# A change to a kernel

A Trainium2 kernel in Tile. Each change is traced through the code before it is run; then its result is given, and at the end why.

## The inputs

From the reference program:

~~~python
D_MODEL = 2048
BATCH = 1
SEQ = 256
DEPTH = 2
DEC_BATCH = 8
DEC_SEQ = 1
PAST_LEN = 2048
PAGE_SIZE = 128
N_MIXERS = 2
N_CONV_LAYERS = (DEPTH + 1) // N_MIXERS
N_HGRN_LAYERS = DEPTH // N_MIXERS
D_CONV = D_MODEL
CONV_WIDTH = 31
HGRN_EXPAND = 128
HGRN_HEADS = D_MODEL // HGRN_EXPAND
HGRN_DK = HGRN_EXPAND
HGRN_DV = D_MODEL // HGRN_HEADS
CHUNK = 64
D_FF = 5632
FFN_WIDTH = 3
EPS = 1e-6
kernel_name = "hybrid_conformer_hgrn2_convffn_step"
_drawn_inputs = setup_inputs
def setup_inputs(seed: int = 0) -> dict:
    key = jax.random.key(seed)
    ks = jax.random.split(key, 32)
    def nrm(k, shape, scale):
        return jax.random.normal(k, shape, dtype=jnp.float32) * scale
    D = D_MODEL
    return {
        'x_prompt': nrm(ks[0], (BATCH, SEQ, D), 1.0),
        'x_sample': nrm(ks[1], (DEC_BATCH, DEC_SEQ, D), 1.0),
        'state_conv': nrm(ks[2], (N_CONV_LAYERS, DEC_BATCH, CONV_WIDTH - 1, D_CONV), 0.5),
        'state_hgrn': nrm(ks[3], (N_HGRN_LAYERS, DEC_BATCH, HGRN_HEADS, HGRN_DK, HGRN_DV), 0.3),
        'state_ffn': nrm(ks[4], (DEPTH, DEC_BATCH, FFN_WIDTH - 1, 2 * D_FF), 1.0),
        'norm_mix': 1.0 + nrm(ks[5], (DEPTH, D), 0.02),
        'norm_ffn': 1.0 + nrm(ks[6], (DEPTH, D), 0.02),
        'norm_final': 1.0 + nrm(ks[7], (D,), 0.02),
        'conv_w_pw1': nrm(ks[8], (N_CONV_LAYERS, D, 2 * D_CONV), D ** -0.5),
        'conv_b_pw1': nrm(ks[9], (N_CONV_LAYERS, 2 * D_CONV), 0.02),
        'conv_w_dw': nrm(ks[10], (N_CONV_LAYERS, CONV_WIDTH, D_CONV), CONV_WIDTH ** -0.5),
        'conv_b_dw': nrm(ks[11], (N_CONV_LAYERS, D_CONV), 0.02),
        'conv_ln_g': 1.0 + nrm(ks[12], (N_CONV_LAYERS, D_CONV), 0.02),
        'conv_ln_b': nrm(ks[13], (N_CONV_LAYERS, D_CONV), 0.02),
        'conv_w_pw2': nrm(ks[14], (N_CONV_LAYERS, D_CONV, D), D_CONV ** -0.5),
        'conv_b_pw2': nrm(ks[15], (N_CONV_LAYERS, D), 0.02),
        'hgrn_w_q': nrm(ks[16], (N_HGRN_LAYERS, D, HGRN_HEADS * HGRN_DK), D ** -0.5),
        'hgrn_w_f': nrm(ks[17], (N_HGRN_LAYERS, D, HGRN_HEADS * HGRN_DK), D ** -0.5),
        'hgrn_w_i': nrm(ks[18], (N_HGRN_LAYERS, D, HGRN_HEADS * HGRN_DV), D ** -0.5),
        'hgrn_w_g': nrm(ks[19], (N_HGRN_LAYERS, D, D), D ** -0.5),
        'hgrn_w_o': nrm(ks[20], (N_HGRN_LAYERS, D, D), D ** -0.5),
        'hgrn_lb_raw': nrm(ks[21], (N_HGRN_LAYERS, HGRN_HEADS * HGRN_DK), 1.0),
        'hgrn_norm_g': 1.0 + nrm(ks[22], (N_HGRN_LAYERS, D), 0.02),
        'ffn_w_up': nrm(ks[23], (DEPTH, D, 2 * D_FF), D ** -0.5),
        'ffn_w_dw': nrm(ks[24], (DEPTH, FFN_WIDTH, 2 * D_FF), FFN_WIDTH ** -0.5),
        'ffn_b_dw': nrm(ks[25], (DEPTH, 2 * D_FF), 0.02),
        'ffn_w_down': nrm(ks[26], (DEPTH, D_FF, D), D_FF ** -0.5),
    }
def setup_inputs(seed=0):
    import zlib
    import numpy as np
    out = dict(_drawn_inputs(seed))
    spreads = {}
    factors = {'norm_final': 7.904,
     'conv_ln_g': 3.535,
     'conv_ln_b': 3.67,
     'hgrn_norm_g': 22.235,
     'ffn_b_dw': 2.981,
     'norm_ffn': 2.761,
     'conv_b_pw2': 4.614}
    for name, (base, spread) in spreads.items():
        noise = np.random.default_rng([zlib.crc32(name.encode()), seed]).standard_normal(out[name].shape)
        drawn = base * np.exp(spread * noise) if base else spread * noise
        out[name] = __import__('jax').numpy.asarray(drawn.astype(out[name].dtype))
    for name, factor in factors.items():
        out[name] = (out[name] * factor).astype(out[name].dtype)
    return out
~~~

## The kernel

This version passes the check below. Parts that the changes do not touch are left out, as marked.

~~~python
from contextlib import ExitStack
from itertools import zip_longest
import concourse.bass as bass
import concourse.tile as tile
from concourse import mybir
from concourse._compat import with_exitstack
F32 = mybir.dt.float32
F32R = mybir.dt.float32r
I32 = mybir.dt.int32
AF = mybir.ActivationFunctionType
ALU = mybir.AluOpType
AX = mybir.AxisListType
PSUM = bass.MemoryType.PSUM
DRAM = bass.MemoryType.DRAM
P = 128
D = 2048
KT = D // P
SEQ = 256
NB = 8
T = SEQ + NB
CW = 31
HEADS = 16
DFF = 5632
FT = DFF // P
CHUNKS = 4
FC = FT // CHUNKS
EPS = 1e-6
LV = [0, 1, 2, 4, 8, 16, 32]
_FIELDS = [
# ... lines 30 to 33 left out
COL, NPAR = {}, 0
for _n, _w in _FIELDS:
    COL[_n] = NPAR
    NPAR += _w
SPLIT = {KT + i for i in range(5, KT)} | {6, 8, 10, 12}
NATIVE = {("pw1", n) for n in range(2 * KT) if n not in SPLIT} | {("pw2", 0), ("pw2", 1), ("ho", 0)}
AHEAD = 2
LOADS = 4
TAPS, TAPS_NEXT, TAPS_LAST = (8, 18, CW), (12, 24, CW), (7, 13, 19)
FAR_PE = TAPS_LAST[2]
B = 32
NL = len(LV) - 1
GATE_AFTER = (3, 4, 6, 7, 9, 10, 12, 13, 15)
HGRN, _g = [], 0
for _h in range(HEADS):
    HGRN += [("hf", _h), ("hq", _h), ("hi", _h)]
    if _h in GATE_AFTER:
        HGRN.append(("hg", _g))
        _g += 1
HGRN += [("hg", _h) for _h in range(_g, HEADS)]
@with_exitstack
def kernel_body(ctx: ExitStack, tc: tile.TileContext, a: dict):
    nc = tc.nc
    vec, act, pe, pool = nc.vector, nc.scalar, nc.tensor, nc.gpsimd
    ctx.enter_context(tc.manual_schedule(engines={mybir.EngineType.PE, mybir.EngineType.Activation, mybir.EngineType.DVE, mybir.EngineType.Pool}))
    cp = ctx.enter_context(tc.tile_pool(name="cp", bufs=1))
    sp = ctx.enter_context(tc.tile_pool(name="sp", bufs=1))
    wp = ctx.enter_context(tc.tile_pool(name="wp", bufs=3))
    ps = None
    def bank(name):
        return ps.tile([P, 512], F32, tag="pt", name=name)
    def stat_bank(name):
        return bank(name) if conv else ps.tile([P, 512], F32, tag="st", name=name, bufs=1)
    xall = cp.tile([P, KT, T], F32, tag="x", name="x")
    x = [xall[:, k, :] for k in range(KT)]
    par = cp.tile([P, NPAR], F32, tag="par", name="par")
    cst = cp.tile([P, P + len(LV) * 64], F32, tag="cst", name="cst")
    ones = cp.tile([P, P], F32, tag="ones", name="ones")
    vec.memset(ones, 1.0)
    near = COL["w_dw"]
    nc.sync.dma_start(par[:, :near], a["par"][:, :near])
    ident = cst[:, :P]
    def pcol(name, i):
        c = COL[name] + i
        return par[:, c : c + 1]
    order = []
    for i in range(KT):
        order += [("pw1", KT + i), ("pw1", i)]
    order += [("pw2", i) for i in range(KT)]
    def ffn_order(layer):
        ups = [[(f"up{layer}", j) for f in range(c * FC, c * FC + FC) for j in (f, FT + f)] for c in range(CHUNKS)]
        dns = [[(f"dn{layer}", c * KT + n) for n in range(KT)] for c in range(CHUNKS)]
        seq = ups[0]
        for c in range(1, CHUNKS):
            seq = seq + ups[c] + dns[c - 1]
        return seq + dns[-1]
# ... lines 90 to 93 left out
    raw, parts = {}, {}
    cnt = dict(load=0, hi=0, lo=0, use=0)
    def depth(key):
        return FC if key[0].startswith("dn") else KT
    def load(between=None):
        if cnt["load"] < len(order):
            key = order[cnt["load"]]
            w = wp.tile([P, KT, P], F32, tag="w", name=f"w_{key[0]}_{key[1]}")
            src = a[key[0]][key[1]].rearrange("p (k m) -> p k m", m=P)
            if between is None:
                nc.sync.dma_start(w[:, : depth(key), :], src)
            else:
                for k in range(0, KT, 4):
                    between(k)
                    nc.sync.dma_start(w[:, k : k + 4, :], src[:, k : k + 4, :])
            raw[key] = w
            cnt["load"] += 1
    def split_hi():
        if cnt["hi"] < len(order):
            key = order[cnt["hi"]]
            cnt["hi"] += 1
            if key in NATIVE:
                parts[key] = (raw.pop(key), None)
                return
            kk = depth(key)
            wh = wp.tile([P, KT, P], F32R, tag="wh", name=f"wh_{key[0]}_{key[1]}")
            act.copy(wh[:, :kk, :], raw[key][:, :kk, :])
            parts[key] = (wh, None)
    def split_lo():
        if cnt["lo"] < len(order):
            key = order[cnt["lo"]]
            cnt["lo"] += 1
            if key in NATIVE:
                return
            kk = depth(key)
            wl = wp.tile([P, KT, P], F32R, tag="wl", name=f"wl_{key[0]}_{key[1]}")
            wh = parts[key][0]
            vec.tensor_tensor(out=wl[:, :kk, :], in0=raw.pop(key)[:, :kk, :], in1=wh.bitcast(F32)[:, :kk, :], op=ALU.subtract)
            parts[key] = (wh, wl)
    def upto(what, fn, i):
        while cnt[what] < min(i, len(order)):
            fn()
    todo = [([], [], []) for _ in range(12)]
    def later(slots, fn, last=False, first=False):
        todo[slots][0 if first else 2 if last else 1].append(fn)
    def turn():
        todo.append(([], [], []))
        return todo.pop(0)
    def flush():
        for _ in range(len(todo)):
            for fns in turn():
                for fn in fns:
                    fn()
    def step(pt, ww, k, last, rhs, full):
        wh, wl = ww
        if wl is None:
            pe.matmul(pt[:, :T], wh[:, k, :], full[k], start=(k == 0), stop=last)
            return
        rh, rl = rhs[k]
        pe.matmul(pt[:, :T], wh[:, k, :], rh, start=(k == 0), stop=False)
        pe.matmul(pt[:, :T], wh[:, k, :], rl, start=False, stop=False)
        pe.matmul(pt[:, :T], wl[:, k, :], rh, start=False, stop=last)
    def slot(keys, rhs, full=None, ahead=AHEAD):
        upto("hi", split_hi, cnt["use"] + len(keys))
        upto("lo", split_lo, cnt["use"] + len(keys))
        pts = []
        for key in keys:
            assert order[cnt["use"]] == key, (order[cnt["use"]], key)
            cnt["use"] += 1
            pts.append((bank(f"p_{key[0]}_{key[1]}"), parts.pop(key)))
        upto("load", load, cnt["use"] - 1 + LOADS)
        for k in range(depth(keys[0])):
            for pt, ww in pts:
                step(pt, ww, k, k == depth(keys[0]) - 1, rhs, full)
        begin, early, late = turn()
        for fn in begin:
            fn()
        upto("hi", split_hi, cnt["use"] + ahead)
        for fn in early:
            fn()
        upto("lo", split_lo, cnt["use"] + ahead)
        for fn in late:
            fn()
        return [pt for pt, _ in pts]
    def rsqrt_steps(y, v, t):
        yi = y.bitcast(I32)
        yield vec.tensor_scalar(out=yi, in0=v.bitcast(I32), scalar1=1, scalar2=None, op0=ALU.arith_shift_right)
        yield vec.tensor_scalar(out=yi, in0=yi, scalar1=-1.0, scalar2=float(0x5F3759DF), op0=ALU.mult, op1=ALU.add)
        for _ in range(3):
            yield vec.tensor_tensor(out=t, in0=v, in1=y, op=ALU.mult)
            yield vec.scalar_tensor_tensor(out=t, in0=t, scalar=-0.5, in1=y, op0=ALU.mult, op1=ALU.mult)
            yield vec.scalar_tensor_tensor(out=y, in0=t, scalar=1.5, in1=y, op0=ALU.add, op1=ALU.mult)
    def rsqrt(y, v, t):
        for _ in rsqrt_steps(y, v, t):
            pass
    class Stats:
        def __init__(self, name, apart=False):
            self.name, self.n, self.apart = name, 0, apart
            self.y = sp.tile([P, T], F32, tag="rstd", name=f"rstd_{name}", bufs=2)
        def square(self, src):
            sq = sp.tile([P, T], F32, tag="sq", name=f"sq_{self.name}_{self.n}", bufs=3)
            act.activation(sq, src, AF.Square)
            return sq
        def add(self, sq):
            self.last = sq
            if self.n == KT - 1 and self.apart:
                return
            if self.n == 0:
                self.acc = sp.tile([P, T], F32, tag="acc", name=f"acc_{self.name}")
                self.first = sq
            else:
                vec.tensor_tensor(out=self.acc, in0=self.first if self.n == 1 else self.acc, in1=sq, op=ALU.add)
            self.n += 1
        def finish(self, pt=None):
            if pt is None:
                pt = stat_bank(f"st_{self.name}")
                pe.matmul(pt[:, :T], ones, self.acc, start=True, stop=True)
            v = sp.tile([P, T], F32, tag="nv", name=f"nv_{self.name}")
            t = sp.tile([P, T], F32, tag="nt", name=f"nt_{self.name}")
            vec.tensor_scalar(out=v, in0=pt[:, :T], scalar1=1.0 / D, scalar2=EPS, op0=ALU.mult, op1=ALU.add)
            rsqrt(self.y, v, t)
    def high(k, src, name, scale=None, h=None):
        if h is None:
            h = sp.tile([P, T], F32R, tag=f"h{k}", name=f"h_{name}_{k}")
        if scale is None:
            act.copy(h, src)
        else:
            act.activation(h, src, AF.Identity, scale=scale)
        return h
    def low(k, src, h, name, scale=None, lo=None):
        if lo is None:
            lo = sp.tile([P, T], F32R, tag=f"l{k}", name=f"l_{name}_{k}")
        if scale is None:
            vec.tensor_tensor(out=lo, in0=src, in1=h.bitcast(F32), op=ALU.subtract)
        else:
            vec.scalar_tensor_tensor(out=lo, in0=src, scalar=scale, in1=h.bitcast(F32), op0=ALU.mult, op1=ALU.subtract)
        return h, lo
    def residual(n, pt, st, hl, name, scale, bias=None):
        hold = {}
        def add():
            if bias is None:
                vec.tensor_tensor(out=x[n], in0=x[n], in1=pt[:, :T], op=ALU.add)
            else:
                vec.scalar_tensor_tensor(out=x[n], in0=pt[:, :T], scalar=bias, in1=x[n], op0=ALU.add, op1=ALU.add)
            if st is not None:
                hold["sq"] = st.square(x[n])
            if hl is not None:
                hl.append(high(n, x[n], name, scale(n)))
            elif st is not None:
                act.activation(x[n], x[n], AF.Identity, scale=pcol("norm_final", n))
        def rest():
            if hl is not None:
                hl[n] = low(n, x[n], hl[n], name, scale(n))
            if st is not None:
                st.add(hold["sq"])
        later(0, add)
        later(0, rest, last=True)
    lb = cp.tile([P, KT], F32, tag="lb", name="lb")
    lbc = cp.tile([P, KT], F32, tag="lbc", name="lbc")
    def lower_bounds():
        r = par[:, COL["lb_raw"] : COL["lb_raw"] + KT].unsqueeze(2)
        e = cp.tile([P, KT, 1], F32, tag="e", name="e")
        vec.tensor_reduce(out=lb, in_=r, axis=AX.X, op=ALU.max)
        vec.tensor_tensor(out=e, in0=r, in1=lb.unsqueeze(2), op=ALU.subtract)
        act.activation(e, e, AF.Exp)
        vec.tensor_reduce(out=lb, in_=e, axis=AX.X, op=ALU.add)
        vec.reciprocal(lb, lb)
        vec.tensor_tensor(out=e, in0=e, in1=lb.unsqueeze(2), op=ALU.mult)
        vec.tensor_tensor(out=lb, in0=e[:, :, 0], in1=e[:, :, 0], op=ALU.subtract)
        vec.tensor_scalar(out=lbc, in0=lb, scalar1=-1.0, scalar2=1.0, op0=ALU.mult, op1=ALU.add)
    with ExitStack() as ph:
        gp = ph.enter_context(tc.tile_pool(name="gp", bufs=1))
        ps = ph.enter_context(tc.tile_pool(name="ps_conv", bufs=3, space=PSUM))
        conv = True
        cstate = gp.tile([P, KT, CW - 1, NB], F32, tag="cstate", name="cstate")
        lower_bounds()
        load(lambda k: nc.sync.dma_start(xall[:, k : k + 4, :], a["x"][:, k : k + 4, :]))
        upto("load", load, 2)
        nc.sync.dma_start(par[:, near:], a["par"][:, near:])
        upto("load", load, 3)
        nc.sync.dma_start(cstate, a["cs"])
        st = Stats("mix0")
        xr = []
        for k in range(KT):
            sq = st.square(x[k])
            t = sp.tile([P, T], F32, tag=f"h{k}", name=f"xr{k}")
            vec.tensor_scalar(out=t, in0=x[k], scalar1=pcol("norm_mix", k), scalar2=None, op0=ALU.mult)
            st.add(sq)
            xr.append(t)
        csum = gp.tile([P, KT, NB], F32, tag="csum", name="csum")
        ulast = gp.tile([P, KT, CW - 1 + NB], F32, tag="ulast", name="ulast")
        wall = par[:, COL["w_dw"] : COL["w_dw"] + KT * CW].rearrange("p (k j) -> p k j", j=CW)
        def conv_state():
            vec.tensor_tensor(out=cstate, in0=cstate, in1=wall[:, :, : CW - 1].unsqueeze(3).to_broadcast((P, KT, CW - 1, NB)),
                              op=ALU.mult)
            vec.tensor_reduce(out=csum, in_=cstate.rearrange("p k j b -> p k b j"), axis=AX.X, op=ALU.add)
        NM = 3
        c, m = [], {}
        def square(i):
            sq = m["sq", i] = sp.tile([P, T], F32, tag="sq", name=f"sq_ln_{i}", bufs=3)
            act.activation(sq, c[i], AF.Square)
        def summed(i):
            sq = m.pop(("sq", i))
            if i == 0:
                both = ps.tile([P, 2, SEQ], F32, tag="dq", name="dq", bufs=1)
                for r, z in enumerate("dq"):
                    m[z] = both[:, r, :], gp.tile([P, NB], F32, tag=z + "sum", name=z + "sum")
                    pool.memset(m[z][1], 0.0)
            for z, t in zip("dq", (c[i], sq)):
                own, tail = m[z]
                if i == 0:
                    vec.tensor_copy(own, t[:, :SEQ])
                else:
                    vec.tensor_tensor(out=own, in0=own, in1=t[:, :SEQ], op=ALU.add)
                pool.tensor_tensor(out=tail, in0=tail, in1=t[:, SEQ:], op=ALU.add)
        def sigmoid(i, pg):
            sg = m["sg", i] = gp.tile([P, T], F32, tag="sg", name=f"sg{i}", bufs=2)
            if i == 0:
                vec.tensor_tensor(out=sg, in0=pg[:, :T], in1=st.y, op=ALU.mult)
                pg = sg
            act.activation(sg, pg[:, :T], AF.Sigmoid, bias=pcol("b_pw1", KT + i))
        def glu(i, pa):
            sg = m.pop(("sg", i))
            u = gp.tile([P, T], F32, tag="u", name=f"u{i}", bufs=3)
            if i == 0:
                vec.tensor_tensor(out=u, in0=pa[:, :T], in1=st.y, op=ALU.mult)
                pa = u
            vec.scalar_tensor_tensor(out=u, in0=pa[:, :T], scalar=pcol("b_pw1", i), in1=sg, op0=ALU.add, op1=ALU.mult)
            m[i] = u
        def weight(i, d):
            return pcol("w_dw", i * CW + CW - 1 - d)
        def tap(i, dst, d, first):
            vec.scalar_tensor_tensor(out=dst[:, d - first : SEQ - first], in0=m[i][:, : SEQ - d], scalar=weight(i, d),
                                     in1=dst[:, d - first : SEQ - first], op0=ALU.mult, op1=ALU.add)
        def begin_sums(i):
            u, last = m[i], i == KT - 1
            odd_from, top, end = TAPS_LAST if last else TAPS_NEXT if i == KT - 2 else TAPS
            even = m["even", i] = ps.tile([P, 512], F32, tag="even", name=f"even{i}", bufs=2)[:, :T]
            odd = m["odd", i] = ps.tile([P, 512], F32, tag="odd", name=f"odd{i}", bufs=2)[:, odd_from:SEQ]
            act.activation(even, u, AF.Identity, scale=weight(i, 0), bias=pcol("b_dw", i))
            act.activation(odd, u[:, : SEQ - odd_from], AF.Identity, scale=weight(i, odd_from))
            ci = gp.tile([P, T], F32, tag=f"c{i}", name=f"c{i}")
            c.append(ci)
            m["products", i] = list(range(top, end))
            near = [d for d in range(1, odd_from)], [d for d in range(odd_from + 1, top)]
            m["taps", i] = [t for pair in zip_longest(*near) for t in ((even, pair[0], 0), (odd, pair[1], odd_from)) if t[1]]
        def open_far(i):
            far = m["far", i] = gp.tile([P, SEQ], F32, tag="far", name=f"far{i}", bufs=2)
            if i < NM:
                pool.memset(far, 0.0)
            else:
                act.mul(far, m["m0"][:, :SEQ], -1.0)
        def keep_last(i):
            act.copy(ulast[:, i, :], m[i][:, SEQ - CW + 1 :])
        def products(i, n):
            for d in m["products", i][:n]:
                z = gp.tile([P, SEQ - TAPS_LAST[1]], F32, tag="z", name=f"z{i}_{d}", bufs=6)[:, : SEQ - d]
                act.activation(z, m[i][:, : SEQ - d], AF.Identity, scale=weight(i, d))
                far = m["far", i][:, d:]
                pool.tensor_tensor(out=far, in0=far, in1=z, op=ALU.add)
            m["products", i] = m["products", i][n:]
        def taps(i, n):
            for t in m["taps", i][:n]:
                tap(i, *t)
            m["taps", i] = m["taps", i][n:]
        def end_sums(i):
            assert not m.pop(("taps", i)) and not m.pop(("products", i))
            even, odd, far = m.pop(("even", i)), m.pop(("odd", i)), m.pop(("far", i))
            near = SEQ - odd.shape[-1]
            vec.tensor_tensor(out=c[i][:, :SEQ], in0=even[:, :SEQ], in1=far, op=ALU.add)
            vec.tensor_tensor(out=c[i][:, SEQ:], in0=even[:, SEQ:], in1=csum[:, i, :], op=ALU.add)
            vec.tensor_tensor(out=c[i][:, near:SEQ], in0=odd, in1=c[i][:, near:SEQ], op=ALU.add)
            if i == KT - 1:
                vec.tensor_tensor(out=c[i][:, FAR_PE:SEQ], in0=m["pt"][:, FAR_PE:SEQ], in1=c[i][:, FAR_PE:SEQ], op=ALU.add)
        diag = {}
        def diagonals():
            free = gp.tile([P, CW - FAR_PE, P], F32, tag="cstate", name="diag")
            for d in range(FAR_PE, CW):
                diag[d] = free[:, d - FAR_PE, :]
                act.activation(diag[d], ident, AF.Identity, scale=weight(KT - 1, d))
        def diagonal_taps():
            u = m[KT - 1]
            pt = m["pt"] = bank("p_taps")
            for d in range(FAR_PE, CW):
                pe.matmul(pt[:, d:SEQ], diag[d], u[:, : SEQ - d], start=(d == FAR_PE), stop=(d == CW - 1))
        def centre():
            pm = bank("pm0")
            pe.matmul(pm[:, :T], ones, c[0], start=True, stop=True)
            m["m0"] = gp.tile([P, T], F32, tag="m0", name="m0")
            act.mul(m["m0"], pm[:, :T], 1.0 / P)
            later_tiles = csum[:, NM:, :]
            vec.tensor_tensor(out=later_tiles, in0=later_tiles, in1=m["m0"][:, SEQ:].unsqueeze(1).to_broadcast((P, KT - NM, NB)), op=ALU.subtract)
        def catch_up(j):
            vec.tensor_tensor(out=c[j], in0=c[j], in1=m["m0"], op=ALU.subtract)
            square(j)
        def collected():
            for z in "dq":
                own = gp.tile([P, T], F32, tag=z + "all", name=z + "all")
                act.copy(own[:, :SEQ], m[z][0])
                act.copy(own[:, SEQ:], m[z][1])
                m[z] = own
        xg = []
        def normalise():
            st.finish()
            for k in range(KT):
                g = gp.tile([P, T], F32, tag=f"xg{k}", name=f"xg{k}")
                vec.tensor_tensor(out=g, in0=xr[k], in1=st.y, op=ALU.mult)
                xg.append(g)
        xhl = []
        def high_parts(half):
            xhl.extend(high(k, xg[k], "xg") for k in range(half * KT // 2, (half + 1) * KT // 2))
        def low_parts(half):
            for k in range(half * KT // 2, (half + 1) * KT // 2):
                xhl[k] = low(k, xg[k], xhl[k], "xg")
        later(0, normalise, last=True)
        later(2, conv_state, last=True)
        for half in range(2):
            later(5 + half, lambda half=half: high_parts(half), last=True)
            later(7 + half, lambda half=half: low_parts(half), last=True)
        for i in range(KT):
            first = i == 0
            if i == 1:
                nc.sync.dma_start(cst, a["cst"])
                nc.sync.dma_start(a["o_conv_old"], a["cs"][:, :, 1:, :])
            pg, = slot([("pw1", KT + i)], xhl, xr if first else xg)
            later(0, lambda i=i, pg=pg: sigmoid(i, pg), first=True)
            pa, = slot([("pw1", i)], xhl, xr if first else xg, ahead=AHEAD if i < KT - 1 else 0)
            later(0, lambda i=i, pa=pa: (glu(i, pa), begin_sums(i)), first=True)
            if i >= NM + 2:
                later(0, lambda i=i: summed(i - 1 if i == KT - 1 else i - 2), first=True)
            if i == KT - 1:
                later(0, diagonal_taps)
                later(0, lambda i=i: (products(i, CW), taps(i, CW), collected(), keep_last(i), end_sums(i), square(i)), last=True)
                continue
            if i < NM:
# ... lines 429 to 431 left out
            later(0, lambda i=i: (products(i, 7), taps(i, 8)))
            later(1, lambda i=i: (products(i, CW if i == KT - 2 else 4), keep_last(i), taps(i, CW)))
            if i > 0:
                later(1, lambda i=i: end_sums(i - 1))
            if i > NM:
                later(1, lambda i=i: square(i - 1), last=True)
            if i == KT - 2:
                later(1, lambda i=i: (end_sums(i), square(i), summed(i - 1)), last=True)
            if i == NM - 1:
                later(1, centre, last=True)
# ... lines 442 to 449 left out
        flush()
        nc.sync.dma_start(a["o_conv_new"], ulast)
        upto("load", load, cnt["use"] + 3)
        mu = gp.tile([P, T], F32, tag="m0", name="mu")
        var = sp.tile([P, T], F32, tag="nv", name="var")
        tmp = sp.tile([P, T], F32, tag="nt", name="tmp")
        rl = sp.tile([P, T], F32, tag="rstd", name="rstd_ln", bufs=2)
        p1 = bank("p_mu")
        p2 = bank("p_var")
        for pt, own, last in (p1, m["d"], c[-1]), (p2, m["q"], m["sq", KT - 1]):
            pe.matmul(pt[:, :T], ones, own, start=True, stop=False)
            pe.matmul(pt[:, :T], ones, last, start=False, stop=True)
        act.activation(tmp, p1[:, :T], AF.Square, scale=1.0 / D)
        act.mul(mu, p1[:, :T], 1.0 / D)
        vec.scalar_tensor_tensor(out=var, in0=p2[:, :T], scalar=1.0 / D, in1=tmp, op0=ALU.mult, op1=ALU.subtract)
        vec.tensor_scalar(out=var, in0=var, scalar1=EPS, scalar2=None, op0=ALU.add)
        upto("hi", split_hi, cnt["use"] + 3)
        halves = [tuple(z[:, lo : lo + T // 2] for z in (rl, var, tmp)) for lo in (0, T // 2)]
        for _ in zip(*[rsqrt_steps(*z) for z in halves]):
            pass
        hl = []
        lows = gp.tile([P, KT, T], F32R, tag="cstate", name="lows")
        for i in range(KT):
            vec.tensor_tensor(out=c[i], in0=c[i], in1=mu, op=ALU.subtract)
            vec.tensor_tensor(out=c[i], in0=c[i], in1=rl, op=ALU.mult)
            act.activation(c[i], c[i], AF.Silu, scale=pcol("ln_g", i), bias=pcol("ln_b", i))
            hl.append(high(i, c[i], "ln", h=gp.tile([P, T], F32R, tag=f"xg{i}", name=f"h_ln_{i}")))
            if i == KT // 2:
                upto("lo", split_lo, cnt["use"] + 3)
        def lowers():
            for i in range(KT):
                hl[i] = low(i, c[i], hl[i], "ln", lo=lows[:, i, :])
        later(0, lowers)
        st = Stats("ffn0")
        nxt = []
        for g in [[0, 1]] + [[n] for n in range(2, KT)]:
            pts = slot([("pw2", n) for n in g], hl, c)
            for n, pt in zip(g, pts):
                residual(n, pt, st, nxt, "ffn0", lambda k: pcol("norm_ffn", k), pcol("b_pw2", n))
        flush()
        hl = nxt
    ps = ctx.enter_context(tc.tile_pool(name="ps", bufs=6, space=PSUM))
    conv = False
    def conv_ffn(layer, hl, rs, scale):
        rstd = rs.y
        with ExitStack() as ph:
            fp = ph.enter_context(tc.tile_pool(name="fp", bufs=2))
            f1 = ph.enter_context(tc.tile_pool(name="f1", bufs=1))
            old = [f1.tile([P, 2 * FT, NB], F32, tag=f"old{r}", name=f"old{layer}_{r}") for r in range(2)]
            pre = f1.tile([P, 2 * FT, NB], F32, tag="pre", name=f"pre{layer}")
            new = f1.tile([P, 2 * FT, 2 + NB], F32, tag="new", name=f"new{layer}")
            wv = par[:, COL["ffn_w"] + layer * 2 * FT * 3 : COL["ffn_w"] + (layer + 1) * 2 * FT * 3].rearrange(
                "p (j r) -> p j r", r=3)
            for r in range(2):
                nc.sync.dma_start(old[r], a["fs"][layer, r])
            nc.sync.dma_start(a["o_ffn_old"][layer], old[1])
            def state():
                vec.tensor_tensor(out=pre, in0=old[0], in1=wv[:, :, 0:1].to_broadcast((P, 2 * FT, NB)), op=ALU.mult)
                vec.tensor_tensor(out=old[0], in0=old[1], in1=wv[:, :, 1:2].to_broadcast((P, 2 * FT, NB)), op=ALU.mult)
                vec.tensor_tensor(out=pre, in0=pre, in1=old[0], op=ALU.add)
            later(0, rs.finish, last=True)
            later(0, state, last=True)
            def half(j, which):
                pt, = slot([(f"up{layer}", j)], hl)
                h = fp.tile([P, T], F32, tag="h" + which, name=f"H{layer}_{j}")
                cc = fp.tile([P, T], F32, tag="c" + which, name=f"C{layer}_{j}")
                def evac():
                    vec.tensor_tensor(out=h, in0=pt[:, :T], in1=rstd, op=ALU.mult)
                    act.activation(cc, h, AF.Identity, scale=wv[:, j, 2:3], bias=pcol("ffn_b", layer * 2 * FT + j))
                    act.copy(new[:, j, :], h[:, SEQ - 2 :])
                def conv():
                    for d in (1, 2):
                        vec.scalar_tensor_tensor(out=cc[:, d:SEQ], in0=h[:, : SEQ - d], scalar=wv[:, j, 2 - d : 3 - d],
                                                 in1=cc[:, d:SEQ], op0=ALU.mult, op1=ALU.add)
                    vec.tensor_tensor(out=cc[:, SEQ:], in0=cc[:, SEQ:], in1=pre[:, j, :], op=ALU.add)
# ... lines 525 to 527 left out
            def up(f):
                gh = fp.tile([P, T], F32R, tag="gh", name=f"gh{layer}_{f}", bufs=2 * FC)
                gl = fp.tile([P, T], F32R, tag="gl", name=f"gl{layer}_{f}", bufs=2 * FC)
                cg = half(f, "g")
                later(1, lambda: act.activation(cg, cg, AF.Silu))
                cu = half(FT + f, "u")
                def gate():
                    vec.tensor_tensor(out=cu, in0=cg, in1=cu, op=ALU.mult)
                    act.copy(gh, cu)
                later(1, gate)
                later(1, lambda: vec.tensor_tensor(out=gl, in0=cu, in1=gh.bitcast(F32), op=ALU.subtract), last=True)
                return gh, gl
            st = Stats(f"after{layer}", apart=scale is None)
            nxt = None if scale is None else []
            def down(ch, g):
                end = ch == CHUNKS - 1
                for n in range(KT):
                    pt, = slot([(f"dn{layer}", ch * KT + n)], g)
                    residual(n, pt, st if end else None, nxt if end else None, f"after{layer}", scale)
# ... lines 547 to 557 left out
    hl, st = conv_ffn(0, hl, st, lambda k: pcol("norm_mix", KT + k))
    with ExitStack() as ph:
        hp = ph.enter_context(tc.tile_pool(name="hp", bufs=2))
        h1 = ph.enter_context(tc.tile_pool(name="h1", bufs=1))
        dp = ph.enter_context(tc.tile_pool(name="dp", bufs=2, space=DRAM))
        rstd = st.y
        later(0, st.finish, last=True)
# ... lines 565 to 568 left out
        AT = [h1.tile([P, 2, P], F32, tag=f"AT{i}", name=f"AT{i}") for i in range(2)]
        for t in AT:
            vec.memset(t, 0.0)
        gss = h1.tile([P, HEADS, NB], F32, tag="gss", name="gss")
        NG = P // 32
        alone = []
        def windows():
            for tag in ("acc", "nv"):
                z = sp.tile([P, T], F32, tag=tag, name=f"alone_{tag}")
                vec.memset(z, 0.0)
                alone.append(z)
            m["pos"] = ps.tile([P, 512], F32, tag="st", name="pos", bufs=1)
        o2 = h1.tile([P, HEADS, T], F32, tag="o2", name="o2")
        G = {}
        for i in range(8):
            g = G[1 << i] = h1.tile([P, 2, P >> i, 2], F32, tag=f"G{1 << i}", name=f"G{1 << i}")
            vec.memset(g, 1.0)
        def gated_by(b):
            at = G[b][:, 0, 0, 1:]
            n = SEQ // (2 * b)
            return bass.AP(at.tensor, at.offset, [at.ap[0], [2, n], [2 * n - 1, 2]])
        heads = [dict() for _ in range(HEADS)]
        def normal(pt, tag, name):
            z = hp.tile([P, T], F32, tag=tag, name=name)
            vec.tensor_tensor(out=z, in0=pt[:, :T], in1=rstd, op=ALU.mult)
            return z
        def forget(h, pt):
            d = heads[h]
            d["sm"] = hp.tile([P, NB, P], F32, tag="sm", name=f"sm{h}")
            nc.sync.dma_start(d["sm"], a["hs"][h].rearrange("p (b v) -> p b v", b=NB))
            z = normal(pt, "z", f"zf{h}")
            d["qk"] = hp.tile([P, 3, T], F32, tag="qk", name=f"qk{h}")
            k = d["qk"][:, 2, :]
            fs = d["fs"] = hp.tile([P, NB], F32, tag="fs", name=f"fs{h}")
# ... lines 603 to 608 left out
        def query(h, pt):
            d = heads[h]
            z = d["zq"] = normal(pt, "z", f"zq{h}")
            act.activation(d["qk"][:, 0, :], z, AF.Sigmoid)
        def doubling(h, lo, hi):
# ... lines 614 to 621 left out
            R = d["R"]
            b = lo
            while b < hi:
                n = SEQ // (2 * b)
                g = G[b]
                if 2 * b < SEQ:
                    vec.tensor_tensor(out=gated_by(2 * b), in0=g[:, 0, :, 1].rearrange("p (n s) -> p n s", s=2),
                                      in1=g[:, 1, :, 0].rearrange("p (n s) -> p n s", s=2), op=ALU.mult)
                    R[2 * b] = h1.tile([P, 2, T], F32, tag=f"R{2 * b}", name=f"R{2 * b}_{h}")
# ... lines 631 to 633 left out
                else:
                    K = d["K"] = h1.tile([P, P], F32, tag="K", name=f"K_{h}")
                    vec.tensor_scalar(out=K, in0=R[b][:, 1, :b], scalar1=g[:, 1, 0, 0:1], scalar2=None, op0=ALU.mult)
                b *= 2
        def value(h, pt):
            d = heads[h]
            v = d["v"] = hp.tile([P, T], F32, tag="v", name=f"v{h}")
            act.copy(v, pt[:, :T])
        def flip(h):
            d = heads[h]
            v = d["v"]
            pv = d["pv"] = bank(f"pv{h}")
            for i in range(2):
                pe.transpose(pv[:, i * P : (i + 1) * P], v[:, i * P : (i + 1) * P], ident)
            pe.transpose(pv[:NB, 2 * P : 3 * P], v[:, SEQ:], ident)
        rtok = h1.tile([P, 3], F32, tag="rtok", name="rtok")
        def turned():
            pr = bank("p_rtok")
            for i in range(2):
                pe.transpose(pr[:, i * P : (i + 1) * P], rstd[:, i * P : (i + 1) * P], ident)
            pe.transpose(pr[:NB, 2 * P : 3 * P], rstd[:, SEQ:], ident)
            act.copy(rtok[:, :2], pr[:, : 2 * P].rearrange("p (i t) -> p i t", i=2)[:, :, 0])
            act.copy(rtok[:NB, 2:3], pr[:NB, 2 * P : 2 * P + 1])
        def rows(h):
            d = heads[h]
            pv = d.pop("pv")
            vs = hp.tile([NB, P], F32, tag="vs", name=f"vs{h}", bufs=1)
            act.activation(vs, pv[:NB, 2 * P : 3 * P], AF.Identity, scale=rtok[:NB, 2:3])
            V = d["V"] = hp.tile([P, 2, P], F32, tag="V", name=f"V{h}", bufs=1)
            for i in range(2):
                act.activation(V[:, i, :], pv[:, i * P : (i + 1) * P], AF.Identity, scale=rtok[:, i : i + 1])
            vd = dp.tile([NB, P], F32, tag="vd", name=f"vd{h}")
            nc.sync.dma_start(vd, vs)
            vb = d["vb"] = hp.tile([P, NB, P], F32, tag="vb", name=f"vb{h}", bufs=1)
            nc.sync.dma_start(vb, vd.rearrange("b v -> (b v)").partition_broadcast(P).rearrange("p (b v) -> p b v", b=NB))
        def scores(h):
            d = heads[h]
            R, qk, K = d["R"], d["qk"], d["K"]
            pl = d["pl"] = ps.tile([P, 2, NL, B], F32, tag="pl", name=f"pl{h}", bufs=1)
# ... lines 673 to 692 left out
        def select(h):
            d = heads[h]
            pa, pl, W = d.pop("pa"), d.pop("pl"), AT[h % 2]
            Kt = d["Kt"] = hp.tile([P, 2, P], F32, tag="Kt", name=f"Kt{h}", bufs=1)
# ... lines 697 to 699 left out
            A1 = d["A1"] = hp.tile([P, P], F32, tag="A1", name=f"A1_{h}", bufs=1)
# ... lines 701 to 704 left out
            wd = heads[h]["wd"] = hp.tile([P, 2, B], F32, tag="wd", name=f"wd{h}", bufs=1)
            vec.tensor_reduce(out=wd, in_=pl.rearrange("p o l t -> p o t l"), axis=AX.X, op=ALU.add)
        def place(h):
            for r in range(0, P, B):
                act.copy(AT[h % 2][r : r + B, :, r : r + B], heads[h]["wd"][r : r + B])
        def decay(h):
            d = heads[h]
            fs, sm = d["fs"], d["sm"]
            d["ks"] = hp.tile([P, NB], F32, tag="ks", name=f"ks{h}")
            act.copy(d["ks"], d["qk"][:, 2, SEQ:])
            act.copy(alone[h % 2][:, HEADS - 1 : 32 * NB : 32], d["qk"][:, 0, SEQ:])
            for b in range(NB):
                act.activation(sm[:, b, :], sm[:, b, :], AF.Identity, scale=fs[:, b : b + 1])
        def sample_state(h):
            d = heads[h]
            k, sm, vb = d["ks"], d["sm"], d["vb"]
            for b in range(NB):
                yield vec.scalar_tensor_tensor(out=sm[:, b, :], in0=vb[:, b, :], scalar=k[:, b : b + 1], in1=sm[:, b, :],
                                               op0=ALU.mult, op1=ALU.add)
            nc.sync.dma_start(a["o_hs"][h].rearrange("p (b v) -> p b v", b=NB), sm)
        def outputs(h):
            d = heads[h]
            Kt, V, A1, W = d["Kt"], d["V"], d["A1"], AT[h % 2]
            po = d["po"] = bank(f"po{h}")
            pe.matmul(po[:, 2 * P : 3 * P], Kt[:, 0, :], V[:, 0, :], start=True, stop=False)
            pe.matmul(po[:, 2 * P : 3 * P], Kt[:, 1, :], V[:, 1, :], start=False, stop=True)
            pe.matmul(po[:, P : 2 * P], A1, V[:, 0, :], start=True, stop=False)
            pe.matmul(po[:, P : 2 * P], W[:, 1, :], V[:, 1, :], start=False, stop=True)
            pe.matmul(po[:, :P], W[:, 0, :], V[:, 0, :], start=True, stop=True)
        def sample_outputs(h):
            sm, z, pos = heads[h]["sm"], alone[h % 2], m["pos"]
            for j in range(NB // NG):
                for g in range(NG):
                    b = NG * j + g
                    w = HEADS - 1 + 32 * b - (HEADS * j + h)
                    pe.matmul(pos[32 * g : 32 * g + 32, :P], z[:, w : w + 32], sm[:, b, :],
                              start=(h == j == 0), stop=(h == HEADS - 1 and j == NB // NG - 1))
        def squares(h):
            d = heads[h]
            po = d["po"]
            junk = hp.tile([P, P], F32, tag="junk", name=f"junk{h}", bufs=1)
            ss = d["ss"] = hp.tile([P, 2], F32, tag="ss", name=f"ss{h}")
            for i in range(2):
                act.activation(junk, po[:, i * P : (i + 1) * P], AF.Square, accum_out=ss[:, i : i + 1])
            So = hp.tile([P, P], F32, tag="So", name=f"So{h}")
            act.copy(So, po[:, 2 * P : 3 * P])
            nc.sync.dma_start(a["o_hp"][h], So)
        def head_norm(h):
            d = heads[h]
            ss = d["ss"]
            tt = hp.tile([P, 2], F32, tag="tt", name=f"tt{h}")
            d["rr"] = hp.tile([P, 2], F32, tag="rr", name=f"rr{h}")
            vec.tensor_scalar(out=ss, in0=ss, scalar1=1.0 / P, scalar2=EPS, op0=ALU.mult, op1=ALU.add)
            yield from rsqrt_steps(d["rr"], ss, tt)
        def sample_state_and_norm(h):
            for _ in zip_longest(sample_state(h), head_norm(h)):
                pass
        def normed(h):
            d = heads[h]
            po, rr = d.pop("po"), d["rr"]
            on = d["on"] = hp.tile([P, 2, P], F32, tag="on", name=f"on{h}", bufs=1)
            for i in range(2):
                act.activation(on[:, i, :], po[:, i * P : (i + 1) * P], AF.Identity, scale=rr[:, i : i + 1])
        def flop(h):
            d = heads[h]
            on = d["on"]
            pt = d["pot"] = bank(f"pot{h}")
            for i in range(2):
                pe.transpose(pt[:, i * P : (i + 1) * P], on[:, i, :], ident)
        def columns(h):
            act.copy(o2[:, h, :SEQ], heads[h].pop("pot")[:, :SEQ])
            heads[h]["done"] = True
        def gates(h, pt):
            z = heads[h]["zg"] = normal(pt, "z", f"zg{h}")
            s = heads[h]["gs"] = hp.tile([P, T], F32, tag="gsig", name=f"gsig{h}", bufs=2)
            act.activation(s, z, AF.Sigmoid)
        def gated(h):
            assert heads[h]["done"]
            z, s = heads[h]["zg"], heads[h]["gs"]
            vec.scalar_tensor_tensor(out=s, in0=z, scalar=pcol("hgrn_g", h), in1=s, op0=ALU.mult, op1=ALU.mult)
            heads[h]["gated"] = True
            vec.tensor_copy(gss[:, h, :], s[:, SEQ:])
            vec.tensor_tensor(out=o2[:, h, :SEQ], in0=o2[:, h, :SEQ], in1=s[:, :SEQ], op=ALU.mult)
        def sample_rows():
            m["rows"] = hp.tile([P, P], F32, tag="on", name="sample_rows", bufs=1)
            act.copy(m["rows"], m["pos"][:, :P])
        def sample_columns():
            m["pc"] = bank("p_sc")
            pe.transpose(m["pc"][:, :P], m["rows"], ident)
        def sample_squares():
            m["sq"] = hp.tile([P, P], F32, tag="ssq", name="sample_sq", bufs=1)
            act.activation(m["sq"], m["pc"][:, :P], AF.Square)
        def sample_sum():
            m["ps"] = bank("p_so")
            pe.matmul(m["ps"][:, :P], ones, m["sq"], start=True, stop=True)
        def sample_norm():
            two = hp.tile([P, 2, P], F32, tag="V", name="sample_two", bufs=1)
            r, v = two[:, 0, :], two[:, 1, :]
            vec.tensor_scalar(out=v, in0=m["ps"][:, :P], scalar1=1.0 / P, scalar2=EPS, op0=ALU.mult, op1=ALU.add)
            rsqrt(r, v, m["sq"])
            turn = lambda t: t.rearrange("p (g j h) -> p g j h", g=NG, h=HEADS)
            vec.tensor_tensor(out=o2[:, :, SEQ:].rearrange("p h (j g) -> p g j h", g=NG), in0=turn(m["pc"][:, :P]), in1=turn(r),
                              op=ALU.mult)
        ohl = []
        def free_highs():
            for i in range(1, 8):
                t = h1.tile([P, 2, T], F32R, tag=f"R{1 << i}", name=f"h_o_R{i}")
                yield from (t[:, 0, :], t[:, 1, :])
            for i in range(2):
                yield hp.tile([P, T], F32R, tag="v", name=f"h_o_v{i}")
        def free_lows():
            yield h1.tile([P, T], F32R, tag="G1", name="l_o_G")
            for tag, n in ("qk", 2), ("sm", 2), ("vb", 1):
                for i in range(n):
                    t = hp.tile([P, 3, T], F32R, tag=tag, name=f"l_o_{tag}{i}", bufs=n)
                    yield from (t[:, j, :] for j in range(3))
        his, los = free_highs(), free_lows()
        def parted(last):
            lo, hi = len(ohl), last + 1
            for h in range(lo, hi):
                ohl.append(high(h, o2[:, h, :], "o", h=next(his)))
            for h in range(lo, hi):
                ohl[h] = low(h, o2[:, h, :], ohl[h], "o", lo=next(los))
        def samples_gated(lo, hi):
            assert all(heads[h]["gated"] for h in range(lo, hi))
            vec.tensor_tensor(out=o2[:, lo:hi, SEQ:], in0=o2[:, lo:hi, SEQ:], in1=gss[:, lo:hi, :], op=ALU.mult)
# ... lines 831 to 871 left out
        st = Stats("ffn1")
# ... lines 873 to 880 left out
    _, st = conv_ffn(1, hl, st, None)
    with ExitStack() as ph:
        yp = ph.enter_context(tc.tile_pool(name="yp", bufs=1))
        Q = D // 4
        y = [yp.tile([P, D], F32, tag=f"y{i}", name=f"y{i}") for i in range(2)]
        ys = yp.tile([P, KT, NB], F32, tag="ys", name="ys")
        turned = {}
        def turn_back(i, c, pt):
            turned[i, c] = pt
            for j in range(4):
                pe.transpose(pt[:, j * P : (j + 1) * P], x[4 * c + j][:, i * P : (i + 1) * P], ident)
        pt = ps.tile([P, 512], F32, tag="st", name="p_ss", bufs=1)
# ... lines 893 to 900 left out
        for i in range(2):
            turn_back(i, 1, ps.tile([P, 512], F32, tag="pl", name=f"p_y{i}_1", bufs=1))
        steps, r = [], []
        for s, w in (pt[:, 0:SEQ:P], 2), (pt[:, SEQ:T], NB):
            v, t, z = (yp.tile([P, w], F32, tag=f"{name}{w}", name=f"final_{name}{w}") for name in "vtr")
# ... lines 906 to 908 left out
        for _ in zip(*steps):
# ... lines 910 to 922 left out
_OUT_SHAPES = {
# ... lines 924 to 935 left out
    def tiles(w):
        k, n = w.shape
        return np.ascontiguousarray(w.reshape(k // P, P, n // P, P).transpose(2, 1, 0, 3)).reshape(n // P, P, k)
    def chans(v):
        v = v.reshape(-1, P)
        return v.T
# ... lines 942 to 947 left out
    m["pw1"] = tiles(g["conv_w_pw1"][0])
# ... lines 949 to 987 left out
    return tuple(np.ascontiguousarray(o) for o in out)
def kernel(**inputs):
    import concourse.bacc as _bacc
    from concourse.bass_utils import run_bass_kernel_spmd as _run
    nc = _bacc.Bacc("TRN2", target_bir_lowering=False, num_devices=1)
    arrays = {f"in_{n}": v for n, v in _layout(inputs).items()}
    aps = {n[3:]: nc.dram_tensor(n, v.shape, mybir.dt.from_np(v.dtype), kind="ExternalInput").ap() for n, v in arrays.items()}
    for n, shape in _OUT_SHAPES.items():
        aps[n] = nc.dram_tensor(n, shape, F32, kind="ExternalOutput").ap()
    with tile.TileContext(nc) as tc:
        kernel_body(tc, aps)
    r = _run(nc, [arrays], core_ids=[0])
    return _unpack(r.results[0])
~~~

## The check

Each version is built for the chip and then run in the instruction-level simulator with its race detector on. The run must end, and the outputs must be finite and agree with the reference within bounds. A version can fail by a data race, a semaphore race, a deadlock, NaN or inf, wrong values, a read of memory that it has not written, or a refusal by the build. The simulator fills memory that was never written with NaN and refuses most reads of bytes that still belong to an earlier tile. Tile gives a tile its slot at its first write; tiles of one tag take their slots in the order in which the code first writes them, while other ready work may be reordered; a deadlock over slots is found when the kernel is built.

## Change 1, to the kernel above

~~~diff
--- before.py
+++ after.py
@@ -37,6 +37,8 @@
     NPAR += _w
 SPLIT = {KT + i for i in range(5, KT)} | {6, 8, 10, 12}
 NATIVE = {("pw1", n) for n in range(2 * KT) if n not in SPLIT} | {("pw2", 0), ("pw2", 1), ("ho", 0)}
+FIRST = ((0, 2), (2, 4), (4, 8), (8, 12), (12, 16))
+WAKE = 10
 AHEAD = 2
 LOADS = 4
 TAPS, TAPS_NEXT, TAPS_LAST = (8, 18, CW), (12, 24, CW), (7, 13, 19)
@@ -103,9 +105,9 @@
             if between is None:
                 nc.sync.dma_start(w[:, : depth(key), :], src)
             else:
-                for k in range(0, KT, 4):
-                    between(k)
-                    nc.sync.dma_start(w[:, k : k + 4, :], src[:, k : k + 4, :])
+                for k, e in FIRST:
+                    between(k, e)
+                    nc.sync.dma_start(w[:, k:e, :], src[:, k:e, :])
             raw[key] = w
             cnt["load"] += 1
     def split_hi():
@@ -153,7 +155,7 @@
         pe.matmul(pt[:, :T], wh[:, k, :], rh, start=(k == 0), stop=False)
         pe.matmul(pt[:, :T], wh[:, k, :], rl, start=False, stop=False)
         pe.matmul(pt[:, :T], wl[:, k, :], rh, start=False, stop=last)
-    def slot(keys, rhs, full=None, ahead=AHEAD):
+    def slot(keys, rhs, full=None, ahead=AHEAD, amid=None):
         upto("hi", split_hi, cnt["use"] + len(keys))
         upto("lo", split_lo, cnt["use"] + len(keys))
         pts = []
@@ -163,6 +165,8 @@
             pts.append((bank(f"p_{key[0]}_{key[1]}"), parts.pop(key)))
         upto("load", load, cnt["use"] - 1 + LOADS)
         for k in range(depth(keys[0])):
+            if amid is not None and k == KT // 4:
+                amid()
             for pt, ww in pts:
                 step(pt, ww, k, k == depth(keys[0]) - 1, rhs, full)
         begin, early, late = turn()
@@ -183,6 +187,9 @@
             yield vec.tensor_tensor(out=t, in0=v, in1=y, op=ALU.mult)
             yield vec.scalar_tensor_tensor(out=t, in0=t, scalar=-0.5, in1=y, op0=ALU.mult, op1=ALU.mult)
             yield vec.scalar_tensor_tensor(out=y, in0=t, scalar=1.5, in1=y, op0=ALU.add, op1=ALU.mult)
+    def in_halves(y, v, t):
+        for _ in zip(*[rsqrt_steps(*(z[:, lo : lo + T // 2] for z in (y, v, t))) for lo in (0, T // 2)]):
+            pass
     def rsqrt(y, v, t):
         for _ in rsqrt_steps(y, v, t):
             pass
@@ -266,20 +273,29 @@
         ps = ph.enter_context(tc.tile_pool(name="ps_conv", bufs=3, space=PSUM))
         conv = True
         cstate = gp.tile([P, KT, CW - 1, NB], F32, tag="cstate", name="cstate")
+        idle = ps.tile([P, 2, SEQ], F32, tag="dq", name="idle", bufs=1)
+        for _ in range(WAKE):
+            pe.matmul(idle[:, 0, :P], ones, ones, start=True, stop=True)
         lower_bounds()
-        load(lambda k: nc.sync.dma_start(xall[:, k : k + 4, :], a["x"][:, k : k + 4, :]))
+        load(lambda k, e: nc.sync.dma_start(xall[:, k:e, :], a["x"][:, k:e, :]))
         upto("load", load, 2)
         nc.sync.dma_start(par[:, near:], a["par"][:, near:])
         upto("load", load, 3)
         nc.sync.dma_start(cstate, a["cs"])
         st = Stats("mix0")
         xr = []
+        acc = [sp.tile([P, T], F32, tag=tag, name=f"acc_mix{r}") for r, tag in enumerate(("acc", "nt"))]
+        sqs = []
         for k in range(KT):
-            sq = st.square(x[k])
+            sq = gp.tile([P, T], F32, tag=f"c{k}", name=f"sq_mix_{k}")
+            act.activation(sq, x[k], AF.Square)
+            sqs.append(sq)
             t = sp.tile([P, T], F32, tag=f"h{k}", name=f"xr{k}")
             vec.tensor_scalar(out=t, in0=x[k], scalar1=pcol("norm_mix", k), scalar2=None, op0=ALU.mult)
-            st.add(sq)
             xr.append(t)
+            if k > 1:
+                r = k % 2
+                (vec, pool)[r].tensor_tensor(out=acc[r], in0=sqs[r] if k < 4 else acc[r], in1=sq, op=ALU.add)
         csum = gp.tile([P, KT, NB], F32, tag="csum", name="csum")
         ulast = gp.tile([P, KT, CW - 1 + NB], F32, tag="ulast", name="ulast")
         wall = par[:, COL["w_dw"] : COL["w_dw"] + KT * CW].rearrange("p (k j) -> p k j", j=CW)
@@ -393,8 +409,15 @@
                 act.copy(own[:, SEQ:], m[z][1])
                 m[z] = own
         xg = []
+        def summed_squares():
+            m["st"] = stat_bank("st_mix")
+            for r in range(2):
+                pe.matmul(m["st"][:, :T], ones, acc[r], start=r == 0, stop=r == 1)
         def normalise():
-            st.finish()
+            v = sp.tile([P, T], F32, tag="nv", name="nv_mix")
+            t = sp.tile([P, T], F32, tag="nt", name="nt_mix")
+            vec.tensor_scalar(out=v, in0=m["st"][:, :T], scalar1=1.0 / D, scalar2=EPS, op0=ALU.mult, op1=ALU.add)
+            in_halves(st.y, v, t)
             for k in range(KT):
                 g = gp.tile([P, T], F32, tag=f"xg{k}", name=f"xg{k}")
                 vec.tensor_tensor(out=g, in0=xr[k], in1=st.y, op=ALU.mult)
@@ -405,7 +428,7 @@
         def low_parts(half):
             for k in range(half * KT // 2, (half + 1) * KT // 2):
                 xhl[k] = low(k, xg[k], xhl[k], "xg")
-        later(0, normalise, last=True)
+        later(1, normalise, first=True)
         later(2, conv_state, last=True)
         for half in range(2):
             later(5 + half, lambda half=half: high_parts(half), last=True)
@@ -417,7 +440,7 @@
                 nc.sync.dma_start(a["o_conv_old"], a["cs"][:, :, 1:, :])
             pg, = slot([("pw1", KT + i)], xhl, xr if first else xg)
             later(0, lambda i=i, pg=pg: sigmoid(i, pg), first=True)
-            pa, = slot([("pw1", i)], xhl, xr if first else xg, ahead=AHEAD if i < KT - 1 else 0)
+            pa, = slot([("pw1", i)], xhl, xr if first else xg, ahead=AHEAD if i < KT - 1 else 0, amid=summed_squares if first else None)
             later(0, lambda i=i, pa=pa: (glu(i, pa), begin_sums(i)), first=True)
             if i >= NM + 2:
                 later(0, lambda i=i: summed(i - 1 if i == KT - 1 else i - 2), first=True)
@@ -464,9 +487,7 @@
         vec.scalar_tensor_tensor(out=var, in0=p2[:, :T], scalar=1.0 / D, in1=tmp, op0=ALU.mult, op1=ALU.subtract)
         vec.tensor_scalar(out=var, in0=var, scalar1=EPS, scalar2=None, op0=ALU.add)
         upto("hi", split_hi, cnt["use"] + 3)
-        halves = [tuple(z[:, lo : lo + T // 2] for z in (rl, var, tmp)) for lo in (0, T // 2)]
-        for _ in zip(*[rsqrt_steps(*z) for z in halves]):
-            pass
+        in_halves(rl, var, tmp)
         hl = []
         lows = gp.tile([P, KT, T], F32R, tag="cstate", name="lows")
         for i in range(KT):
~~~

### Trace

1. The hunks in order.
 - Constants: `FIRST` gives five k ranges, `WAKE = 10`.
 - `load`: the first weight (tag `w`) and `xall` are fetched by `FIRST`; `between` takes two arguments.
 - `slot`: new `amid`, called before k = 4.
 - `in_halves`: new helper over column halves of y, v, t.
 - Conv prologue: `idle` (PSUM tag `dq`) with ten matmuls.
 - Mix sums: `acc` list on sp tags `acc` and `nt`, squares on gp tags `c0`..`c15`, adds on `vec` and `pool`.
 - `summed_squares`: one bank of tag `pt`, held as `m["st"]`. `normalise` now reads it, with tags `nv` and `nt`.
 - `later(1, normalise, first=True)` replaces `later(0, ..., last=True)`; the second slot of i = 0 receives `amid`.
 - LayerNorm: its inline halves become `in_halves(rl, var, tmp)`.

2. Do the new loads cover everything? `FIRST` is (0,2), (2,4), (4,8), (8,12), (12,16), without gap or overlap up to KT = 16. The only caller with `between` is the first `load`, whose key is `order[0] = ("pw1", 16)`, of depth 16. The lambda takes `k, e` and fills `xall[:, k:e, :]` from the same range of `a["x"]`. Every x[k] and weight block is written by a DMA that Tile orders before its readers.

3. Are the ten wake matmuls legal, and what do they leave behind? `pe.matmul(idle[:, 0, :P], ones, ones, start=True, stop=True)` reads `ones`, written by `vec.memset(ones, 1.0)` near the top. The output is 128 fp32 columns, 512 bytes of one bank. The Trainium skill's PSUM page says a `first_mm` matmul clears the bits and overwrites, so ten repeats carry nothing forward.

 The tag `dq` has bufs=1. Its next tile is `both`, of the same shape [P, 2, 256], first written by `vec.tensor_copy(own, t[:, :SEQ])` in `summed(0)`. That write waits for the release of `idle`, whose only accessors are the ten matmuls at the head of the PE queue. `both` is filled for d and q over all 256 columns before any add reads it, so no byte of `idle` is read. The bank count stays 3 + 1 + 2 + 2 = 8.

4. Does the split sum include every square once? `sqs` gets entries 0 to 15, and adds start at k = 2.
 - k = 2, r = 0: `vec` writes acc[0] = sqs[0] + sq2.
 - k = 3, r = 1: `pool` writes acc[1] = sqs[1] + sq3.
 - k = 4: `k < 4` is false, so acc[0] = acc[0] + sq4. k = 9: acc[1] gains sq9 on `pool`.
 - k = 14 and k = 15 close the two lists.
 Even and odd squares are each counted once, and each accumulator's first access is a full write of [P, 264].

 The Pool adds use fp32 SBUF operands only, which GpSimd may access. The GPSIMD page warns that consecutive Pool instructions are no barrier between cores. Here each core reads in acc[1] only the partitions that it wrote itself, and each add waits for the one before through Tile's tracked dependency on acc[1]. ACT to Pool and ACT to DVE edges are Tile's tracked dependencies.

5. Can the borrowed tags collide? Tag `c{k}` is [P, T] for both tenants. `sq_mix_k` has its last reader in the prologue; the next tenant `ci` is first written in `end_sums(i)` by `vec.tensor_tensor(out=c[i][:, :SEQ], ...)`, much later. In between, `c[i]` is only appended to a list.

 Tag `nt`, bufs=1, holds acc[1] and then `nt_mix`. The last access to acc[1] is the second matmul in `summed_squares`; `nt_mix` is first written by the third step of `rsqrt_steps`. The DVE already waits for that same matmul to read `m["st"]`, so the release precedes the write and no cycle forms. Tag `acc` next serves `Stats("ffn0")`, after the sums are consumed. No tag grows, so no space sum is needed.

6. Is `normalise` still ahead of its consumers? Before the loop it sits in `todo[1][0]`. The first slot's `turn()` pops entry 0, moving it to the head. `later(0, ... sigmoid ..., first=True)` appends behind it, so the list is [normalise, sigmoid(0)]. The second slot calls `amid` at k = 4, setting `m["st"]`, and only afterwards reaches `turn()`. Thus `st.y` is written before `sigmoid(0)` reads it; `glu(0)` comes a turn later.

 Slot 2 is the first to use `xg`, which `normalise` has filled by then. Both slots of i = 0 use keys 16 and 0, which are in `NATIVE`, so `step` takes `full = xr` and never indexes the empty `xhl`. `high_parts` remains at turns 5 and 6, after `xg` exists. The name `st` is still the mix0 object when `normalise` runs.

7. Do the three `pt` banks deadlock? First writes go p_pw1_16, p_pw1_0 (k = 0), st_mix (k = 4).
 - Slot 2's p_pw1_17 needs one bank back; the first to come free is st_mix's, whose only reader after the matmuls is `normalise`'s `vec.tensor_scalar`, emitted in turn 1.
 - Slot 3's p_pw1_1 needs a second, p_pw1_16's, read by `sigmoid(0)` in turn 1.
 - Slot 4's p_pw1_18 needs a third, p_pw1_0's, read in turn 2 by `glu(0)`.
 Each release is emitted before the PE write that needs it. Within slot 1 the PE waits at k = 4 on acc, which depends on x, ACT squares and DVE/Pool adds, none of which needs a later matmul.

8. Does the inserted group damage the open one? p_pw1_0 has accumulated k = 0..3 when `start=r == 0` opens st_mix. The PSUM page limits the clearing to the bank being written. The two tiles occupy different banks, so k = 4 continues on intact bits. The second ones-matmul has start False, stop True and adds to the first. The result is the total over both accumulators, scaled by 1/D as before.

9. Is `in_halves` complete? T // 2 = 132, giving columns 0..131 and 132..263. Each generator issues its instruction before yielding, 11 yields apiece, so `zip` runs both through step 11 and the twelfth request only ends the loop. The inner generator is unpacked at once, so `lo` holds the right value. The LayerNorm call is the removed code with the same operands. In `normalise`, v is written over all of T first, and y over both halves before the `xg` products.

10. The removed `st.add` and `st.finish` for mix0 take away `acc_mix0` and `nv_mix0`/`nt_mix0`. Does anything still read them? `st.acc` is read only in `finish`, now uncalled for this object, while `st.y` is created in the constructor and written by `in_halves`. Lines 429 to 431 and 442 to 449 are left out and untouched by the diff.

11. Weighing: no fault survived. The riskiest new access is the reuse of `nt` by acc[1] and then `nt_mix`, closed by `vec.tensor_scalar(out=v, in0=m["st"][:, :T], ...)`, which must follow the matmul that last reads acc[1]. Next is the `amid` group inside an open accumulation, closed by separate banks. The forecast is that the version passes.

Verdict before the run: it passes the check (chance of passing: 92 in 100).

### Result

The version passed the check. It also gave the right result on a Trainium2 chip.

## Why change 1 passed

A near version read memory that it had not written, or went out of bounds:

~~~text
RuntimeError: Attempt to read data for sbuf tensor rstd_mix0_118 (id: 17) accessed memory that's uninitialized
~~~

From that version to this one:

~~~diff
--- before.py
+++ after.py
@@ -429,5 +429,5 @@
             for k in range(half * KT // 2, (half + 1) * KT // 2):
                 xhl[k] = low(k, xg[k], xhl[k], "xg")
-        later(1, normalise, last=True)
+        later(1, normalise, first=True)
         later(2, conv_state, last=True)
         for half in range(2):
~~~

The easiest place to break was the moment at which `st.y` gets its first write. The change moves that write one turn later, because the sum of squares now enters through `amid` inside the second slot. In the second slot's turn, `sigmoid(0)` reads it: `vec.tensor_tensor(out=sg, in0=pg[:, :T], in1=st.y, op=ALU.mult)`. Both callbacks sit in the same entry of `todo`, and `slot` runs its lists as `begin`, `early`, `late`.

`later(1, normalise, first=True)` is appended before the loop, so `begin` is [normalise, sigmoid(0)] and `in_halves(st.y, v, t)` is emitted ahead of the read. In the near version `last=True` puts `normalise` in `late`, while `sigmoid(0)` stays in `begin`. The read is then emitted before any write of the tile. The message names `rstd_mix0_118`, which fits `name=f"rstd_{name}"` with name `mix0`, and calls it uninitialized. It does not name the reading instruction; `sigmoid(0)` is the likely one, being the first reader of `st.y` in the code.

The deciding rule comes from the code: the list order in `slot`, and append order within a list. `amid` at k = 4 also precedes `turn()`, so `m["st"]` exists when `normalise` runs.

The trace in hindsight. The forecast was right. Step 6 decided it: it pops the entries turn by turn, gets [normalise, sigmoid(0)] and concludes that `st.y` is written before it is read; the near run fails exactly when that order is lost. No step's conclusion is found false; one clause of step 10 is, since `add` also reads `self.acc`, but `add` too is no longer called for this object. The recounts agree: 3 + 1 + 2 + 2 = 8 banks, 2 + 3 × 3 = 11 yields, halves of 132 columns, fourteen adds over two accumulators from sixteen squares. Step 11 ranks the reuse of `nt` as riskiest, while the near fault lies in step 6's order. The result settles the doubts over the `pt` banks, the `nt` hand-over and the inserted matmul group. Step 3 names `summed(0)`, whose call is not in the printed lines, but its conclusion does not depend on where that call stands.

To carry over. When a change moves a producer into a later turn of a callback queue, list that turn's `begin`, `early` and `late` contents in append order and check that the first write of each shared tile precedes its first reader there.
